# A change to a kernel

A Trainium2 kernel in raw Bass. Each change is traced through the code before it is run; then its result is given, and at the end why.

## The inputs

From the reference program:

~~~python
D_MODEL = 1024
BATCH = 1
SEQ = 512
DEPTH = 1
CHUNK = 64
EPS = 1e-6
A_HEADS = 8
A_KV_HEADS = 2
A_HEAD_DIM = 64
A_GROUP = A_HEADS // A_KV_HEADS
A_WINDOW = 128
A_WINDOW_CHUNKS = A_WINDOW // CHUNK
REL_BUCKETS = 32
REL_MAX_DIST = 128
B_HEADS = 4
B_KEY_DIM = 128
B_VAL_DIM = 128
B_CONV = 4
B_CONV_CH = 2 * B_HEADS * B_KEY_DIM + B_HEADS * B_VAL_DIM
MEM_LEN = 256
X_HEADS = 4
X_HEAD_DIM = 128
N_GROUPS = 4
EXPERTS_PER_GROUP = 8
N_EXPERTS = N_GROUPS * EXPERTS_PER_GROUP
TOP_K_IN_GROUP = 2
D_EXPERT = 256
IN_SIZES = (A_HEADS * A_HEAD_DIM, A_KV_HEADS * A_HEAD_DIM, A_KV_HEADS * A_HEAD_DIM,
            B_HEADS * B_KEY_DIM, B_HEADS * B_KEY_DIM, B_HEADS * B_VAL_DIM, B_HEADS * B_VAL_DIM,
            B_HEADS, B_HEADS, D_MODEL, D_MODEL)
IN_COLS = sum(IN_SIZES)
kernel_name = "hybrid_swa_gdn_hmoe_block"
~~~

The reference program's inputs, by name, type and shape:

~~~text
x: float32 [1, 512, 1024]
mem: float32 [1, 256, 1024]
rel_bias_table: float32 [32, 8]
norm_mix_g: float32 [1, 1024]
w_in: float32 [1, 1024, 4872]
a_sink: float32 [1, 8]
b_conv_w: float32 [1, 4, 1536]
b_A_log: float32 [1, 4]
b_dt_bias: float32 [1, 4]
b_norm_g: float32 [1, 128]
w_up_a: float32 [1, 512, 1024]
w_up_b: float32 [1, 512, 1024]
w_out: float32 [1, 1024, 1024]
norm_x_g: float32 [1, 1024]
norm_mem_g: float32 [1, 1024]
w_cq: float32 [1, 1024, 512]
w_ck: float32 [1, 1024, 512]
w_cv: float32 [1, 1024, 512]
w_co: float32 [1, 512, 1024]
norm_ffn_g: float32 [1, 1024]
w_group_router: float32 [1, 1024, 4]
b_group_router: float32 [1, 4]
w_expert_router: float32 [1, 1024, 32]
b_expert_router: float32 [1, 32]
w_exp_gate: float32 [1, 32, 1024, 256]
w_exp_up: float32 [1, 32, 1024, 256]
w_exp_down: float32 [1, 32, 256, 1024]
norm_final_g: float32 [1024]
~~~

## The kernel

This version passes the check below. Parts that the changes do not touch are left out, as marked.

~~~python
import itertools
from contextlib import ExitStack
import numpy as np
import concourse.bass as bass
from concourse import mybir
F32 = mybir.dt.float32
F32R = mybir.dt.float32r
I32 = mybir.dt.int32
ALU = mybir.AluOpType
ACT = mybir.ActivationFunctionType
AX = mybir.AxisListType.X
P = 128
T = 512
NT = T // P
D = 1024
KD = D // P
EPS = 1e-6
A_HEADS, A_DIM, WIN = 8, 64, 64
# ... lines 19 to 23 left out
NM = MEM // P
# ... lines 25 to 34 left out
LEVELS = [1, 2, 4, 8, 16, 32, 64]
BANKS = 8
TURN = 32
RING = 3
# ... lines 39 to 42 left out
DEEP = 3
LAG = 4
BIG = 1e30
C_AQ, C_AK, C_BQ, C_BZ, C_AB, C_GA, C_GB = 0, 512, 768, 2304, 2816, 2824, 3848
# ... lines 47 to 92 left out
def job_order():
    jobs = [("vec",)] + [("hT", "mix", t, q) for t in range(NT) for q in range(2)]
    jobs += [("z", 0, 0), ("z", 0, 1), ("conv", 0)]
    for i in range(1, 12):
# ... lines 97 to 99 left out
        if i >= 3 and i - 3 < 8:
            jobs.append(("ss", i - 3))
    jobs += [("ab_k",), ("z", 1, 0), ("ab",), ("z", 1, 1), ("gcum",)]
    jobs += [("ak",), ("av",)] + [("aq", j) for j in range(4)]
    def chunk_pair(a, b):
        out = []
        for kind in ("G", "kk", "qk", "tA", "tk", "tAT", "tv"):
            out += [(kind, a), (kind, b)]
# ... lines 108 to 112 left out
        for c in (a, b):
            out += [("u", c)] + [("o1", c)] * (c > 0) + [("S", c)] * (c < NT - 1) + [("o2", c)]
        return out
    delta = chunk_pair(0, 1) + chunk_pair(2, 3)
    pieces = [("gp", f, kk) if kk < KD - 1 else ("ga", f) for f in range(8) for kk in range(KD)]
    for job in delta:
        jobs.append(job)
        for _ in range(pieces_after(job)):
            jobs += pieces[:1]
            pieces = pieces[1:]
# ... lines 123 to 137 stand in the diff
    tail = [("xv", 0), ("xp", 2), ("xv", 1), ("co", 0), ("xp", 3), ("xv", 2), ("T", 0), ("co", 1), ("rt", 0),
            ("xv", 3), ("T", 1), ("co", 2), ("rt", 1), ("pos", 0), ("T", 2)]
    for stage, t in tail:
        if stage in ("xv", "rt", "pos"):
            jobs.append((stage, t))
        else:
            jobs += [("hT", "ffn", t, q) if stage == "T" else (stage, t, q) for q in range(2)]
# ... lines 145 to 158 stand in the diff
    k = job[0]
    if k == "conv":
        return [("w_in", C_BQ + 256 * (job[1] // 2))]
    if k == "z":
        return [("w_in", C_BZ + 256 * job[1])]
    if k == "aq":
        return [("w_in", C_AQ + 128 * (job[1] // 2))]
    if k in ("ak", "av"):
        return [("w_in", C_AK)]
    if k in ("gp", "ga"):
        return [("w_in", C_GA + 256 * (job[1] // 2))]
    if k == "gb":
# ... lines 171 to 178 stand in the diff
        return [("cv", 256 * job[1])]
    if k == "cq":
        return [("cq", 256 * (job[1] // 2))]
    if k == "co":
        return [("co", 512 * job[2])]
    return []
def program(nc, x, mem, rel_bias_table, norm_mix_g, w_in, a_sink, b_conv_w, b_A_log, b_dt_bias, b_norm_g,
            w_up_a, w_up_b, w_out, norm_x_g, norm_mem_g, w_cq, w_ck, w_cv, w_co, norm_ffn_g,
            w_group_router, b_group_router, w_expert_router, b_expert_router,
            w_exp_gate, w_exp_up, w_exp_down, norm_final_g, consts, dest_ids, pad_list, out):
    jobs = job_order()
    at = {job: n for n, job in enumerate(jobs)}
    nth = {}
    for who in ("act", "dve"):
        for n, job in enumerate(j for j in jobs if emptied_by(j) == who):
            nth[job] = n + 1
    xmax_count, xsum_count, sums_after, count = {}, {}, {}, 0
    for hp in range(2):
        for t in range(NT):
            job = ("xs", t, hp)
            xmax_count[job] = count = count + 1
            sums_after[job] = [("xs", t - 1, hp)] * (t > 0) + [job] * (t == NT - 1)
# ... lines 201 to 203 left out
    for job in jobs:
# ... lines 205 to 208 left out
    place = {c: n for n, c in enumerate(chunks)}
    first_use = {}
    for job in jobs:
        for c in chunks_of(job):
            first_use.setdefault(c, job)
# ... lines 214 to 220 stand in the diff
        split_at[said.get(c) or first_use[split_chunks[m - 1]]] = m
    def before_part(m):
        return split_chunks[m - 2] if m >= 2 else None
    bank_index, before_in_bank, held, turn_no = {}, {}, {}, 0
    for n, job in enumerate(jobs):
# ... lines 226 to 231 stand in the diff
        before_in_bank[job] = held.get(bank_index[job])
        held[bank_index[job]] = job
    bias_rows = nc.dram_tensor("bias_rows", (A_HEADS, WIN, BIAS_W), F32, kind="Internal").ap()
    h_rows = nc.dram_tensor("h_rows", (T, D), F32, kind="Internal").ap()
    slot_dest = nc.dram_tensor("slot_dest", (SLOTS, 1), I32, kind="Internal").ap()
    y_half = nc.dram_tensor("y_half", (2 * 2 * T, D // 2), F32, kind="Internal").ap()
    with ExitStack() as ctx:
# ... lines 239 to 243 left out
        xres = sb("xres", [P, NT, D])
        with nc.sbuf_tensor("y_hi", [P, KD, T], F32R) as y_hi:
            pass
        hT = sb("hT", [P, KD, T])
        rows = sb("rows", [P, 2, D])
# ... lines 249 to 257 left out
        with nc.sbuf_tensor("arena", [P, arena_words], F32) as arena:
# ... lines 259 to 307 left out
        cv = arena[:, 15360:16384].rearrange("p (m c) -> p m c", m=NM)
        hT_flat = hT[:, :, :].rearrange("p k t -> p (k t)")
        x_row = [hT_flat[:, D * t:D * t + D] for t in range(NT)]
# ... lines 311 to 331 left out
        squares, var, rstd, newton = cut(20), cut(32), cut(32), cut(32)
# ... lines 333 to 349 left out
        before = cut(160, "p (t e) -> p t e", t=NT + 1)
# ... lines 351 to 375 left out
        lead_in, lead_hi, diag_ready = sem("lead_in"), sem("lead_hi"), sem("diag_ready")
        mem_in = sem("mem_in")
        gains_in = sem("gains_in")
        chunk_in = [sem(f"chunk_in{i}") for i in range(RING)]
        w_hi, w_lo = sem("w_hi"), sem("w_lo")
        h_hi_ready = {k: sem("h_hi_" + k) for k in ("mix", "x", "y", "m", "ox")}
        h_lo_ready = {k: sem("h_lo_" + k) for k in ("mix", "x", "y", "m")}
# ... lines 383 to 385 left out
        squared = sem("squared")
        rstd_ready = sem("rstd_ready")
        rows_ready = sem("rows_ready")
# ... lines 389 to 440 left out
            def after(ins, s=own):
                ins.then_inc(s, 1)
                eng.wait_ge(s, count(s))
# ... lines 444 to 447 left out
        def job_done(eng, job):
            eng.wait_ge(done, at[job] + 1)
        def job_empty(eng, job):
            eng.wait_ge(emptied[emptied_by(job)], nth[job])
        def chunk(c):
            return ring[:, place[c] % RING, :]
# ... lines 454 to 467 left out
        def landed(c):
# ... lines 469 to 481 left out
        def zs_of(job):
            _, n, tp = job
# ... lines 484 to 489 left out
        NORM_TILES = {"mix": 0, "mem": NT, "x": NT + NM}
        HALF = P // 2
# ... lines 492 to 495 left out
        first = [
# ... lines 497 to 501 left out
        small = [
# ... lines 503 to 505 left out
            (w_ab[:, :, 0:8], w_in[0, :, C_AB:C_AB + 8].rearrange("(k p) c -> p k c", p=P)),
# ... lines 507 to 514 left out
        FIRST, SMALL, LATE = 16 * len(first), 16 * len(small), 16 * len(late)
# ... lines 516 to 520 left out
                with eng.Fori(0, EXPERTS, 1) as e:
                    yield r, e, r * EXPERTS + e - EXPERTS
        block = ctx.enter_context(nc.Block())
        def chunk_source(c, lo):
# ... lines 525 to 531 stand in the diff
            w = arena[:, b * EW:(b + 1) * EW] if b < UNROLL - 1 else ring[:, :, :].rearrange("p r w -> p (r w)")
            return [w[:, 0:KD * FE].rearrange("p (k f) -> p k f", k=KD),
                    w[:, KD * FE:2 * KD * FE].rearrange("p (k f) -> p k f", k=KD),
                    w[:, 2 * KD * FE:EW].rearrange("p (k n) -> p k n", k=2)]
        def expert_sources(e):
            pick = bass.ds(e, 1) if not isinstance(e, int) else slice(e, e + 1)
# ... lines 538 to 541 left out
        def _(sp):
            for t in range(NT):
                sp.dma_start(xres[:, t, :], x[0, t * P:(t + 1) * P, :]).then_inc(x_in[t], 16)
            def load_part(b, i):
                sp.dma_start(expert_parts(b)[i], expert_sources(b)[i]).then_inc(w_loaded[b], 16)
            for n, c in enumerate(chunks):
                if n >= RING:
                    chunk_free(sp, chunks[n - RING])
                if n == 0:
                    lead_dst, lead_src = chunk(c).rearrange("p (k c) -> p k c", k=KD), w_in[0, :, c[1]:c[1] + 256].rearrange("(k p) c -> p k c", p=P)
                    sp.dma_start(lead_dst[:, 0:4], lead_src[:, 0:4]).then_inc(lead_in, 16)
                for v, j in itertools.product(range(2), range(2)) if interleaved(c) else []:
                    dst = chunk(c).rearrange("p (k j v c) -> p k j v c", j=2, v=2, c=HALF)[:, :, j, v, :]
# ... lines 555 to 561 stand in the diff
                if n == RING - 1:
                    for dst, src in small:
                        sp.dma_start(dst, src).then_inc(small_in, 16)
                if n == RING + 1:
                    for dst, src in late:
                        sp.dma_start(dst, src).then_inc(late_in, 16)
                if n == place[("w_in", C_GB + 768)]:
                    job_done(sp, ("o2", NT - 1))
                    sp.dma_start(mem_rows, mem[0].rearrange("(t p) d -> p t d", p=P)).then_inc(mem_in, 16)
                if n == place[("ub", 512)]:
# ... lines 572 to 578 stand in the diff
                if n == place[("co", 0)]:
                    job_done(sp, ("ck", 1))
                    for i in range(3):
                        load_part(1, i)
            job_done(sp, ("cq", X_HEADS - 1))
# ... lines 584 to 588 left out
            job_done(sp, ("xs", NT - 1, 1))
            load_part(2, 0)
            job_done(sp, ("xv", NT - 1))
            load_part(2, 1)
            job_done(sp, ("co", NT - 1, 1))
# ... lines 594 to 613 left out
            with sp.If(most > CAP):
                sp.wait_ge(down_done, EXPERTS)
                sp.wait_ge(listed, 16 * 2 * NT)
                for r, e, n in rounds(sp):
                    sp.wait_ge(more_down, n + 1)
                    for lo in (0, CAP):
                        sp.dma_start(y_all[lo:lo + CAP, :], slot_dest.rearrange("(s e) o -> s (e o)", e=EXPERTS)[bass.ds(r * CAP, CAP), :]).then_inc(more_idx_in, 16)
                    for part, src in zip(expert_parts(UNROLL - 1), expert_sources(e)):
                        sp.dma_start(part, src).then_inc(more_w, 16)
# ... lines 623 to 629 left out
            for t in range(NT):
                sp.wait_ge(*((early_fin, t + 1) if t < 2 else (fin_ready, t - 1)))
                sp.dma_start(out[0, t * P:(t + 1) * P, :], xres[:, t, :]).then_inc(out_done, 16)
            sp.wait_ge(out_done, 16 * NT)
        @block.gpsimd
        def _(pool):
            after, _, _, _ = steps(pool, step["pool"])
            after(pool.memset(w_ab[:, :, 8:32], 0.0), ab_clear)
            after(pool.memset(neg_half, -0.5))
            def low_part(m):
# ... lines 640 to 642 left out
                pool.wait_ge(chunk_in[place[c] % RING], landed(c))
                pool.wait_ge(w_hi, m + 1)
                low, full, high = [by_row(tile)[:, :, split_columns(c)] for tile in (low_of_chunk(c), chunk(c), high_of_chunk(c).bitcast(F32))]
                after(pool.tensor_tensor(low, full, high, ALU.subtract), w_lo)
            def low_of_hT(phase, t):
                pool.wait_ge(h_hi_ready[phase], 2 * t + 2)
# ... lines 649 to 651 left out
            for half, ready in enumerate((lead_hi, w_hi)):
                s = slice(half * CHUNK_W // 2, (half + 1) * CHUNK_W // 2)
                pool.wait_ge(ready, 1)
# ... lines 655 to 658 left out
            for job in jobs:
# ... lines 660 to 662 left out
                if job == ("z", 0, 0):
                    pool.wait_ge(squared, NT)
# ... lines 665 to 696 left out
                if k == "xs":
                    _, t, hp = job
# ... lines 699 to 701 left out
                if k == "co" and c == 1:
                    n = 10 + job[1]
                    v, y, y2 = var[:, n:n + 1], rstd[:, n:n + 1], newton[:, n:n + 1]
                    pool.wait_ge(squared, n + 1)
# ... lines 706 to 711 left out
                if k == "rt":
# ... lines 713 to 719 left out
                    pool.dma_start(h_rows[c * P:(c + 1) * P, :], x_row[c]).then_inc(hrow_out[c % 2], 16)
# ... lines 721 to 727 left out
            def gather(i, b):
                if not isinstance(i, int) or i * UNROLL + b >= DEEP:
                    pool.wait_ge(turned, i * UNROLL + (b + 1 - DEEP))
                pool.tensor_copy(idx[b][0:CAP, :], column(idx_all, slice(0, CAP), i, b)).then_inc(idx_set, 1)
# ... lines 732 to 739 left out
            def put(i, b):
                e1 = i * UNROLL + (b + 1)
                pool.tensor_copy(y_idx[b], column(y_all, slice(0, P), i, b)).then_inc(put_set, 1)
# ... lines 743 to 796 left out
        def _(pe):
            def chunk_here(c):
                pe.wait_ge(chunk_in[place[c] % RING], landed(c))
# ... lines 800 to 803 left out
            def split_sums(o, pairs, count=None, place=0):
                count = count or len(pairs)
                for n, ((l_hi, l_lo), (r_hi, r_lo)) in enumerate(pairs, place):
                    pe.matmul(o, l_hi, r_hi, start=(n == 0), stop=False)
                    pe.matmul(o, l_hi, r_lo, start=False, stop=False)
                    ins = pe.matmul(o, l_lo, r_hi, start=False, stop=(n == count - 1))
                return ins
            def w_parts(c, kk, lo, n, k=KD):
                start = kk * (CHUNK_W // k) + lo
                return [part[:, start:start + n] for part in (high_of_chunk(c), low_of_chunk(c))]
            def y_parts(kk):
                return y_hi[:, kk, :], y_lo[:, kk, :]
            def h_parts(kk, columns=slice(0, T)):
                return h_hi[:, kk, columns], h_lo[:, kk, columns]
            def wide(c, k=KD):
                return chunk(c).rearrange("p (k c) -> p k c", k=k)
            def emit(job):
                k, o = job[0], bank_of(job)
                oh4 = o.rearrange("p (h l) -> p h l", h=4)
                for c in chunks_of(job) if job != ("z", 0, 0) else []:
                    if split(job):
                        pe.wait_ge(w_hi, part_of[c] + 1)
# ... lines 826 to 828 left out
                c0 = chunks_of(job)[0] if chunks_of(job) else None
# ... lines 830 to 835 left out
                if k == "hT":
                    _, phase, t, q = job
# ... lines 838 to 847 left out
                    else:
                        pe.wait_ge(rows_ready, NORM_TILES[phase] - NT + t + 1)
                    for j in range(4):
                        source = mem_rows[:, t] if phase == "mem" else rows[:, t % 2]
# ... lines 852 to 878 left out
                if job == ("z", 0, 0):
                    pe.wait_ge(w_hi, 1)
                    for t in range(2):
                        to, tok = o[:, 256 * t:256 * t + 256], slice(t * P, (t + 1) * P)
                        pe.wait_ge(h_hi_ready["mix"], 2 * t + 2)
                        for h_of, w_of in ((h_hi, 0), (h_hi, 1), (h_lo, 0)):
                            if h_of is h_lo:
                                pe.wait_ge(h_lo_ready["mix"], t + 1)
# ... lines 887 to 893 left out
                if k == "z":
                    if job == ("z", 0, 1):
                        pe.wait_ge(h_hi_ready["mix"], 2 * NT)
                        pe.wait_ge(h_lo_ready["mix"], NT)
# ... lines 898 to 910 left out
                if k == "sc":
                    _, t, g = job
# ... lines 913 to 916 left out
                    first = t * P - WIN if t else 0
# ... lines 918 to 926 left out
                if k == "pt":
                    _, t, g = job
# ... lines 929 to 949 left out
                if k in ("G", "kk", "qk", "tA", "tk", "tAT", "tv", "w", "u", "o1", "o2", "S", "ty", "P", "PX"):
# ... lines 951 to 982 left out
                    for h in range(B_HEADS):
                        pairs = {
# ... lines 985 to 992 left out
                            "o2": lambda: [(w["aqk"][:, h], u_sb[:, h])],
                            "S": lambda: [(w["kd"][:, h], u_sb[:, h])],
                        }
                        turn = {"tA": lambda: w["x"][:, h], "tAT": lambda: w["a"][:, h], "tk": lambda: qkv[:, 4 + h, tok],
                                "tv": lambda: qkv[:, 8 + h, tok], "ty": lambda: zs[:, c, h]}
                        if k in turn:
                            ins = pe.transpose(oh4[:, h], turn[k](), ident)
# ... lines 1000 to 1002 left out
                if k in ("ua", "ub"):
                    f = job[1]
                    if f == 0:
                        for sems in (h_hi_ready, h_lo_ready):
# ... lines 1007 to 1022 stand in the diff
                        ins = sums(o[:, MEM * i:MEM * i + MEM], [(wide(chunks_of(job)[0])[:, kk, P * i:P * i + P], memT[:, kk, :]) for kk in range(KD)])
                    return ins
                if k == "cv":
                    job_empty(pe, ("hT", "mem", NM - 1, 1))
                    for m in range(NM):
                        ins = sums(o[:, 256 * m:256 * m + 256], [(memT[:, kk, m * P:(m + 1) * P], wide(c0)[:, kk, :]) for kk in range(KD)])
                    return ins
                if k == "cq":
                    h = job[1]
                    pe.wait_ge(h_hi_ready["x"], 2 * NT)
                    pe.wait_ge(h_lo_ready["x"], NT)
                    pe.wait_ge(pool_lo_ready["x"], NT)
                    return split_sums(o, [(w_parts(c0, kk, P * (h % 2), P), h_parts(kk)) for kk in range(KD)])
                if k == "xs":
                    _, t, hp = job
                    job_empty(pe, ("cq", 2 * hp + 1))
                    job_empty(pe, ("ck", hp))
# ... lines 1040 to 1043 left out
                if k == "xp":
                    _, t, hp = job
# ... lines 1046 to 1056 left out
                if k == "co":
                    _, t, n = job
# ... lines 1059 to 1061 left out
                if k == "rt":
                    t = job[1]
                    job_empty(pe, ("hT", "ffn", t, 1))
# ... lines 1065 to 1075 left out
                if k == "ls":
                    for t in range(NT):
                        pe.wait_ge(list_ready, t + 1)
                        pe.wait_ge(dest_ready, t + 1)
                        for j in range(2):
                            for lo in (0, CAP):
                                ins = pe.matmul(o[lo:lo + CAP, 0:EXPERTS], at_slot[j][:, t, :], dest_of[j][:, t, :],
                                                start=(t == 0 and j == 0), stop=(t == NT - 1 and j == 1), skip_group_check=True)
                    return ins
                if k == "most":
                    pe.wait_ge(before_ready, NT)
# ... lines 1087 to 1093 stand in the diff
                emit(job if job[0] != "sc" else ("sc", job[1], job[2] - 2)).then_inc(done, 1)
            for job in held.values():
                job_empty(pe, job)
            def turn(b, s):
                pe.sem_inc(turning, 1)
                for kk in range(KD):
                    src = xg[:, b % DEEP, :].rearrange("p (d k) -> p k d", k=KD)[:, kk, :]
                    ins = pe.transpose(bank[:, 0, CAP * kk:CAP * kk + CAP], src, ident[0:CAP, 0:CAP])
                ins.then_inc(s, 1)
            def turn_rows(i, b):
                pe.wait_ge(gathered[b], 16 * i + 16)
                turn(b, turned)
            def gate_up(b, x, s):
                gate, up, _ = expert_parts(b)
                for kk in range(KD):
                    for half in range(2):
                        for n, w in enumerate((gate, up)):
                            ins = pe.matmul(bank[CAP * half:CAP * half + CAP, 1, P * n:P * n + P], xgT[:, x, kk, :],
                                            w[:, kk, P * half:P * half + P], start=(kk == 0 and n == 0), stop=(kk == KD - 1),
# ... lines 1113 to 1139 left out
            with pe.If(most > CAP):
                pe.sem_inc(more_down, 1)
                pe.wait_ge(y_sb, EXPERTS + 2)
                for r, e, n in rounds(pe):
                    pe.wait_ge(more_gathered, n * 16 + 16)
                    turn(0, more_turned)
# ... lines 1146 to 1154 left out
        def _(act):
            after, _, _, _ = steps(act, step["act"])
            def copy(o, i, s, scale=1.0):
                after(nc.scalar.activation(o, i, ACT.Copy, scale=scale), s)
            for dst, src in first:
                act.dma_start(dst, src).then_inc(first_in, 16)
            def high_part(m):
                c = split_chunks[m]
                parts_free(act, m)
                act.wait_ge(chunk_in[place[c] % RING], landed(c))
                copy(*(by_row(tile)[:, :, split_columns(c)] for tile in (high_of_chunk(c), chunk(c))), w_hi)
            def high_of_hT(phase, t):
# ... lines 1167 to 1199 stand in the diff
                oh4 = o.rearrange("p (h l) -> p h l", h=4)
                c = job[-1]
                if job in split_at:
                    high_part(split_at[job])
                mine = emptied_by(job) == "act"
                if mine:
                    job_done(act, job)
                e = emptied["act"]
                if k == "o2":
                    act.wait_ge(o_raw, c + 1)
                    for h in range(B_HEADS):
                        n = 4 * c + h
                        after(nc.scalar.activation(oh4[:, h], o_sb[c][:, h], ACT.Square, accum_out=o_stat[:, n:n + 1]), e if h == 3 else step["act"])
# ... lines 1213 to 1215 left out
                if job == ("conv", 8):
                    act.wait_ge(bias_out, 16)
                    act.wait_ge(bias_clear, 1)
                    for lo in (0, WIN):
                        src = bass.AP(tensor=bias_rows.tensor, offset=bias_rows.offset + WIN - 1,
                                      ap=[[BIAS_W - 1, WIN], [WIN * BIAS_W, A_HEADS], [1, 2 * WIN]])
                        act.dma_start(bias[lo:lo + WIN, :, lo:lo + 2 * WIN], src).then_inc(bias_in, 16)
# ... lines 1223 to 1259 left out
                if k == "sc" and c == 3:
# ... lines 1261 to 1263 left out
                    for h in range(A_HEADS):
                        after(nc.scalar.activation(s[:, h], s[:, h], ACT.Exp, bias=stat[:, 8 + h:9 + h], accum_out=sums8[:, h:h + 1]))
                    after(nc.scalar.activation(stat[:, 0:8], stat[:, 0:8], ACT.Exp), p_exp)
                if k == "pt":
# ... lines 1268 to 1270 left out
                    else:
                        copy(pt_prev[HALF:P, 4 * (g - 2):4 * (g - 2) + 4, :], oh4[HALF:P], e)
                if k == "pv":
# ... lines 1274 to 1279 left out
                if k == "w":
                    copy(work["w"][:, c % 2], oh4, e, scale=-1.0)
                if k == "u":
# ... lines 1283 to 1289 stand in the diff
                        job_done(act, ("hT", "mem", NM - 1, 1))
                    copy(y_hi[:, 4 * n:4 * n + 4, :], y, h_hi_ready["y"])
                if k == "ua":
                    act.wait_ge(merged_ready, c + 1)
                    copy(h_hi[:, c, :], gate_a[:, c, :], h_hi_ready["m"])
# ... lines 1295 to 1307 stand in the diff
                    _, t, hp = job
                    act.wait_ge(xmax_ready, xmax_count[job])
                    if t == 0 and hp == 0:
                        act.wait_ge(h_lo_ready["x"], NT)
                        act.wait_ge(pool_lo_ready["x"], NT)
                    for i in range(2):
                        h, so = 2 * hp + i, 16 * t
                        ins = nc.scalar.activation(prob[t][:, h, :], o[:, MEM * i:MEM * i + MEM], ACT.Exp, bias=xstat[:, so + 4 + h:so + 5 + h],
                                                   accum_out=xstat[:, so + 8 + h:so + 9 + h])
                        after(ins, e if i else step["act"])
                if k == "xp":
                    if job[1] >= 2 and c == 0:
                        job_done(act, ("xv", job[1] - 2))
                    copy(probT[job[1] % 2][:, 2 * c:2 * c + 2, :, :].rearrange("p h m t -> p (h m) t"), oh4, e)
                if k == "xv":
                    job_done(act, job)
                    copy(h_hi[:, 0:4, c * P:(c + 1) * P], oh4, h_hi_ready["ox"])
                if k == "co" and c == 1:
                    t = job[1]
                    job_empty(act, job)
                    after(nc.scalar.activation(x_row[t], xres[:, t, :], ACT.Square, accum_out=squares[:, 10 + t:11 + t]), squared)
                if job[:2] == ("hT", "ffn"):
                    _, _, t, q = job
# ... lines 1331 to 1341 left out
            def act_experts(i, count):
                for b in range(count):
                    e1, y = i * UNROLL + b + 1, b % DEEP
                    act.wait_ge(gu_done, e1)
                    nc.scalar.activation(gate_th, bank[:, 1, 0:P], ACT.Tanh, scale=0.5).then_inc(gth_ready, 1)
# ... lines 1347 to 1349 left out
                    nc.scalar.activation(ysb[:, y, :], bank[:, 4 + b % 2, :], ACT.Copy).then_inc(y_sb, 1)
# ... lines 1351 to 1357 left out
            with act.If(most > CAP):
# ... lines 1359 to 1361 left out
                for r, e, n in rounds(act):
                    act.wait_ge(more_gu, n + 1)
                    nc.scalar.activation(gate_th, bank[:, 1, 0:P], ACT.Tanh, scale=0.5).then_inc(more_gth, 1)
                    act.wait_ge(more_down, n + 2)
                    nc.scalar.activation(ysb[:, 0, :], bank[:, 4, :], ACT.Copy).then_inc(more_y, 1)
# ... lines 1367 to 1376 left out
        def _(dve):
            after, mark, tell, counted = steps(dve, step["dve"])
            tt, ts, stt = nc.vector.tensor_tensor, nc.vector.tensor_scalar, nc.vector.scalar_tensor_tensor
# ... lines 1380 to 1388 left out
            def rms(base, n, s=None):
                dve.wait_ge(squared, base + n)
# ... lines 1391 to 1402 left out
            def silu(i):
                dve.wait_ge(th_ready, i + 1)
                after(stt(out=qkv[:, i, :], in0=conv_th[:, i % 2, :], scalar=1.0, in1=conv_y[:, i % 2, :], op0=ALU.add, op1=ALU.mult), silu_ready)
            def low_of_hT(phase, t):
                dve.wait_ge(h_hi_ready[phase], 2 * t + 1)
                s = (slice(0, P), slice(0, 4), slice(t * P, (t + 1) * P))
                after(tt(h_lo[s], hT[s], h_hi[s].bitcast(F32), ALU.subtract), h_lo_ready[phase])
            for job in jobs:
# ... lines 1411 to 1418 left out
                if job == ("gb", 1):
                    job_empty(dve, ("o2", NT - 1))
# ... lines 1421 to 1424 left out
                    rsqrt(o_scale, o_stat, 16)
                    after(tt(o_scale, o_scale, s_q, ALU.mult))
                    for ch, h in itertools.product(range(NT), range(B_HEADS)):
# ... lines 1428 to 1434 stand in the diff
                if k == "vec":
                    after(nc.vector.tensor_copy(cols, o[:, 0:4 * KD + 48]), e)
                    dve.wait_ge(e, 1)
# ... lines 1438 to 1440 left out
                if k == "hT" and mine:
                    _, phase, t, q = job
                    dst = (memT if phase == "mem" else hT)[:, 4 * q:4 * q + 4, t * P:(t + 1) * P]
                    after(tt(dst, oh4, gcol[phase][:, 4 * q:4 * q + 4].rearrange("p (h o) -> p h o", o=1).to_broadcast([P, 4, P]), ALU.mult), e)
                    if phase != "mem":
                        if t and q == 1:
                            low_of_hT(phase, t - 1)
                        if t == NT - 1 and q == 1:
                            low_of_hT(phase, t)
                if k == "conv":
                    y = conv_y[:, c % 2, :]
                    after(ts(y, o, tap(c, 0), None, ALU.mult))
                    for s in range(1, 4):
                        ins = stt(out=y[:, s:T], in0=o[:, 0:T - s], scalar=tap(c, s), in1=y[:, s:T], op0=ALU.mult, op1=ALU.add)
# ... lines 1455 to 1504 left out
                if k == "sc":
                    _, t, g = job
# ... lines 1507 to 1527 left out
                if k in ("kk", "qk"):
                    b, dst, dec = c % 2, *(("x", "a") if k == "kk" else ("aqk", "e"))
# ... lines 1530 to 1546 left out
                if k in ("P", "PX"):
                    b, width = job[1] % 2, LEVELS[job[2]]
# ... lines 1549 to 1568 left out
                if k == "o2":
                    job_done(dve, job)
# ... lines 1571 to 1581 left out
                if k in ("ua", "ub"):
                    job_empty(dve, ("g" + k[1], c))
                    g = (gate_a if k == "ua" else gate_b)[:, c, :]
                    after(stt(out=g, in0=g, scalar=1.0, in1=o, op0=ALU.add, op1=ALU.mult), e)
                    if k == "ua":
                        dve.wait_ge(e, nth[job])
                        dve.wait_ge(e, nth[("ub", c)])
                        after(tt(g, g, gate_b[:, c, :], ALU.add), merged_ready)
                        for kk in [c - 1] * (c > 0) + [c] * (c == KD - 1):
# ... lines 1591 to 1604 stand in the diff
                if k == "xv":
                    dve.wait_ge(h_hi_ready["ox"], c + 1)
                    s = (slice(0, P), slice(0, 4), slice(c * P, (c + 1) * P))
                    after(tt(h_lo[s], oh4, h_hi[s].bitcast(F32), ALU.subtract), e)
                if k == "cv":
                    after(nc.vector.tensor_copy(cv[:, :, 256 * c:256 * c + 256], o.rearrange("p (m c) -> p m c", m=NM)), e)
                if k == "ck":
                    after(nc.vector.tensor_copy(ckT[:, 2 * c:2 * c + 2, :], o.rearrange("p (h m) -> p h m", h=2)), e)
# ... lines 1613 to 1619 stand in the diff
                    job_done(dve, job)
                    after(nc.vector.tensor_reduce(xstat[:, 16 * t + 4 + 2 * hp:16 * t + 6 + 2 * hp], o.rearrange("p (h m) -> p h m", h=2), AX, ALU.max, negate=True), xmax_ready)
                    for summed in sums_after[job]:
# ... lines 1623 to 1625 left out
                if k == "co":
                    _, t, n = job
                    xs = xres[:, t, 512 * n:512 * n + 512]
                    after(tt(xs, xs, o, ALU.add), e)
                if k == "rt":
# ... lines 1631 to 1633 left out
                    job_done(dve, job)
                    r = rstd[:, 10 + c:11 + c]
                    after(stt(out=l_g[:, c, 0:GROUPS], in0=o[:, 0:GROUPS], scalar=r, in1=b_grp, op0=ALU.mult, op1=ALU.add))
                    after(stt(out=l_e[:, c, :], in0=o[:, GROUPS:36], scalar=r, in1=b_exp, op0=ALU.mult, op1=ALU.add))
# ... lines 1638 to 1736 left out
~~~

## The check

Each version is built for the chip and then run in the instruction-level simulator with its race detector on. The run must end, and the outputs must be finite and agree with the reference within bounds. A version can fail by a data race, a semaphore race, a deadlock, NaN or inf, wrong values, a read of memory that it has not written, or a refusal by the build. The simulator fills memory that was never written with NaN and refuses most reads of bytes that still belong to an earlier tile.

## Change 1, to the kernel above

~~~diff
--- before.py
+++ after.py
@@ -123,15 +123,16 @@
     jobs += pieces
     sc = [[("sc", t, 0), ("sc", t, 2), ("sc", t, 1), ("sc", t, 3)] for t in range(NT)]
     pt = [[("pt", t, g) for g in range(4 if t else 2)] for t in range(NT)]
-    jobs += sc[0] + [("gb", 0)] + sc[1] + [("gb", 1), ("gb", 2)] + [("ty", c) for c in range(NT)] + pt[0] + sc[2] + [("gb", 3), ("pv", 0)]
-    jobs += pt[1] + sc[3] + [("gb", 4), ("pv", 1)] + pt[2] + [("gb", 5), ("pv", 2)] + pt[3] + [("gb", 6), ("pv", 3), ("gb", 7)]
+    jobs += sc[0] + [("gb", 0)] + sc[1] + [("gb", 1), ("gb", 2)] + pt[0] + sc[2] + [("gb", 3), ("pv", 0)]
+    jobs += pt[1] + sc[3] + [("gb", 4)] + [("ty", c) for c in range(NT)] + [("pv", 1)] + pt[2] + [("gb", 5), ("pv", 2), ("gb", 6)]
+    jobs += pt[3] + [("gb", 7), ("pv", 3)]
     jobs += [("hT", "mem", t, q) for t in range(NM) for q in range(2)]
     jobs += [("cv", 0), ("cv", 1)]
     for half in range(2):
         jobs += [(k, f) for k in ("ub", "ua") for f in range(4 * half, 4 * half + 4)]
-    jobs += [("wo", q, tp) for q in range(4) for tp in range(2)]
+    jobs += [(k, n, t) for n in range(2) for k in ("wp", "wo") for t in range(NT)]
     turn = [[("hT", "x", t, q) for q in range(2)] for t in range(NT)]
-    jobs += [("ck", 0)] + turn[0] + turn[1] + turn[2] + turn[3] + [("ck", 1)]
+    jobs += turn[0] + turn[1] + [("ck", 0)] + turn[2] + turn[3] + [("ck", 1)]
     for hp in range(2):
         jobs += [("cq", 2 * hp)] + [("xp", t, 0) for t in range(2)] * hp + [("cq", 2 * hp + 1)] + [("xs", t, hp) for t in range(NT)]
     jobs += [("xp", 0, 1), ("xp", 1, 1)]
@@ -145,14 +146,15 @@
     jobs += [("co", 3, 0), ("rt", 2), ("pos", 1), ("co", 3, 1), ("pos", 2), ("hT", "ffn", 3, 0), ("hT", "ffn", 3, 1), ("rt", 3), ("pos", 3)]
     jobs += [("ls",), ("most",)]
     return jobs
+PARTIAL = ("gp", "wp")
 SOFTMAX_AT = {("gb", 1): 0, ("sc", 2, 0): 1, ("sc", 3, 0): 2, ("gb", 5): 3}
 ON_ACT = {"o2", "tAT", "w", "u", "ty", "ga", "gb", "pt", "pv", "aq", "ak", "av", "cq", "xs", "xp"}
 def split(job):
-    return job[0] in ("conv", "z", "ak", "aq", "gp", "ga", "gb", "ua", "ub", "wo", "cq", "co")
+    return job[0] in ("conv", "z", "ak", "aq", "gp", "ga", "gb", "ua", "ub", "wp", "wo", "cq", "co")
 def low_in_place(c):
     return c[0] in ("ua", "ub") or c == ("wo", 0) or (c[0] == "w_in" and (c[1] < C_BQ or c[1] >= C_GA))
 def emptied_by(job):
-    if job[0] == "gp":
+    if job[0] in PARTIAL:
         return None
     return "act" if job[0] in ON_ACT or job[:2] == ("hT", "ffn") else "dve"
 def chunks_of(job):
@@ -171,8 +173,8 @@
         return [("w_in", C_GB + 256 * (job[1] // 2))]
     if k in ("ua", "ub"):
         return [(k, 512 * (job[1] // 4))]
-    if k == "wo":
-        return [("wo", 256 * job[1])]
+    if k in ("wp", "wo"):
+        return [("wo", 2 * job[1] + (k == "wo"))]
     if k == "ck":
         return [("ck", 256 * job[1])]
     if k == "cv":
@@ -214,7 +216,7 @@
     split_chunks = [c for c in chunks if split(first_use[c])]
     part_of = {c: m for m, c in enumerate(split_chunks)}
     split_at = {}
-    said = {("ub", 0): ("cv", 0), ("co", 512): ("xv", 0)}
+    said = {("w_in", C_GB + 256): ("o2", NT - 1), ("ub", 0): ("cv", 0), ("co", 512): ("xv", 0)}
     for n, job in enumerate((("P", 0, 1), ("PX", 0, 5), ("P", 2, 1), ("PX", 2, 5))):
         said["w_in", C_GA + 256 * (n + 1)] = job
     for m, c in enumerate(split_chunks[1:], 1):
@@ -226,6 +228,8 @@
         gates = at["gp", 0, 0] <= n <= at["ga", 7]
         if job[0] in ("gp", "ga"):
             bank_index[job] = BANKS - 1
+        elif job[0] == "wo":
+            bank_index[job] = bank_index["wp", job[1], job[2]]
         else:
             turn_no = (turn_no + 1) % (BANKS - 1 if gates else BANKS)
             bank_index[job] = turn_no
@@ -525,7 +529,10 @@
             kind, c0 = c
             if kind == "ua":
                 return w_up_a[0, 4 * lo:4 * lo + 256, c0:c0 + 512].rearrange("(k p) c -> p k c", p=HALF)
-            w, width = {"w_in": (w_in, 256), "ub": (w_up_b, 512), "wo": (w_out, 256), "ck": (w_ck, 256),
+            if kind == "wo":
+                rows_of, columns_of = slice(512 * (c0 % 2), 512 * (c0 % 2) + 512), slice(512 * (c0 // 2), 512 * (c0 // 2) + 512)
+                return w_out[0, rows_of, columns_of].rearrange("(k p) c -> p k c", p=P)[lo:lo + HALF]
+            w, width = {"w_in": (w_in, 256), "ub": (w_up_b, 512), "ck": (w_ck, 256),
                         "cv": (w_cv, 256), "cq": (w_cq, 256), "co": (w_co, 512)}[kind]
             return w[0, :, c0:c0 + width].rearrange("(k p) c -> p k c", p=P)[lo:lo + HALF]
         def expert_parts(b):
@@ -555,7 +562,7 @@
                     src = w_in[0, :, c[1] + 256 * v + HALF * j:c[1] + 256 * v + HALF * j + HALF].rearrange("(k p) c -> p k c", p=P)
                     sp.dma_start(dst, src).then_inc(chunk_in[n % RING], 16)
                 for lo in (0, HALF) if not interleaved(c) else []:
-                    dst, src = chunk(c)[lo:lo + HALF, :].rearrange("p (k c) -> p k c", k=4 if c[0] in ("ua", "ub", "co") else 8), chunk_source(c, lo)
+                    dst, src = chunk(c)[lo:lo + HALF, :].rearrange("p (k c) -> p k c", k=4 if c[0] in ("ua", "ub", "wo", "co") else 8), chunk_source(c, lo)
                     if n == 0:
                         dst, src = dst[:, 4:KD], src[:, 4:KD]
                     sp.dma_start(dst, src).then_inc(chunk_in[n % RING], 16)
@@ -572,7 +579,7 @@
                     job_done(sp, ("pt", NT - 1, 3))
                     for t in range(NT):
                         sp.dma_start(xres[:, t, :], x[0, t * P:(t + 1) * P, :]).then_inc(x_in[t], 16)
-                if n == place[("wo", 768)]:
+                if n == place[("wo", 3)]:
                     sp.wait_ge(merged_ready, KD)
                     for i in range(3):
                         load_part(0, i)
@@ -1007,16 +1014,12 @@
                             pe.wait_ge(sems["y"], 1 if k == "ub" else 2)
                     off, first = P * (f % 4), 0 if k == "ua" else 4
                     return split_sums(o, [(w_parts(c0, kk, off, P, 4), y_parts(first + kk)) for kk in range(4)])
-                if k == "wo":
-                    _, q, tp = job
-                    for i in range(2):
-                        t = 2 * tp + i
-                        def merged_parts(kk):
-                            if (q, tp, i) == (0, 0, 0):
-                                pe.wait_ge(h_lo_ready["m"], kk + 1)
-                            return h_parts(kk, slice(t * P, (t + 1) * P))
-                        ins = split_sums(o[:, 256 * i:256 * i + 256], ((merged_parts(kk), w_parts(c0, kk, 0, 256)) for kk in range(KD)), KD)
-                    return ins
+                if k in ("wp", "wo"):
+                    _, n, t = job
+                    first = 4 if k == "wo" else 0
+                    if n == 0 and t == 0:
+                        pe.wait_ge(h_lo_ready["m"], first + 4)
+                    return split_sums(o, [(h_parts(first + kk, slice(t * P, (t + 1) * P)), w_parts(c0, kk, 0, 512, 4)) for kk in range(4)], KD, first)
                 if k == "ck":
                     job_empty(pe, ("hT", "mem", NM - 1, 1))
                     for i in range(2):
@@ -1087,7 +1090,7 @@
                     return sums(o[:, 0:EXPERTS], [(const(K_ONES), before[:, NT, :])])
                 raise AssertionError(job)
             for n, job in enumerate(jobs):
-                if before_in_bank[job] and before_in_bank[job][0] != "gp":
+                if before_in_bank[job] and before_in_bank[job][0] not in PARTIAL:
                     job_empty(pe, before_in_bank[job])
                 if job[0] == "sc" and job[2] < 2:
                     continue
@@ -1167,33 +1170,31 @@
                 for q in range(2):
                     job_empty(act, ("hT", phase, t, q))
                     copy(h_hi[:, 4 * q:4 * q + 4, t * P:(t + 1) * P], hT[:, 4 * q:4 * q + 4, t * P:(t + 1) * P], h_hi_ready[phase])
+            def scaled_rows(phase, t, source):
+                base = NORM_TILES[phase]
+                act.wait_ge(rstd_ready, {"mem": 1, "x": 2 + t // 2}[phase])
+                if t >= 2:
+                    job_done(act, ("hT", phase, t - 2, 1))
+                dst = rows[:, t % 2, :] if phase != "mem" else source
+                after(nc.scalar.activation(dst, source, ACT.Copy, scale=rstd[:, base + t:base + t + 1]), rows_ready)
             def norm_rows(phase, tiles, source):
                 base = NORM_TILES[phase]
-                for t in range(tiles) if phase != "x" else []:
+                for t in range(tiles):
                     dst = rows[:, t % 2, :] if phase != "mem" else o_flat
                     if phase == "mix":
                         act.wait_ge(x_in[t], 16)
                     after(nc.scalar.activation(dst, source(t), ACT.Square, accum_out=squares[:, base + t:base + t + 1]), squared)
                 if phase == "mix":
                     lead = chunk(split_chunks[0])
-                    for half, (landed, n, ready) in enumerate(((lead_in, 16, lead_hi), (chunk_in[0], 32, w_hi))):
+                    for half, (landed_on, n, ready) in enumerate(((lead_in, 16, lead_hi), (chunk_in[0], 32, w_hi))):
                         s = slice(half * CHUNK_W // 2, (half + 1) * CHUNK_W // 2)
-                        act.wait_ge(landed, n)
+                        act.wait_ge(landed_on, n)
                         copy(w_high[:, 0, s], lead[:, s], ready)
                     for t in range(tiles):
                         high_of_hT(phase, t)
                     return
                 for t in range(tiles):
-                    act.wait_ge(rstd_ready, {"mem": 1, "x": 2 + t // 2}[phase])
-                    if t >= 2:
-                        job_done(act, ("hT", phase, t - 2, 1))
-                    dst = rows[:, t % 2, :] if phase != "mem" else source(t)
-                    after(nc.scalar.activation(dst, source(t), ACT.Copy, scale=rstd[:, base + t:base + t + 1]), rows_ready)
-                    if phase != "mem" and t >= 2:
-                        high_of_hT(phase, t - 2)
-                if phase != "mem":
-                    high_of_hT(phase, tiles - 2)
-                    high_of_hT(phase, tiles - 1)
+                    scaled_rows(phase, t, source(t))
             norm_rows("mix", NT, lambda t: xres[:, t, :])
             for n, job in enumerate(jobs):
                 k, o = job[0], bank_of(job)
@@ -1283,7 +1284,7 @@
                     copy(u_sb[:, :, :], oh4, e)
                 if k == "ty":
                     copy(ybT[:, :, c * P:(c + 1) * P], oh4, e)
-                if job in (("gb", 4), ("cv", 0)):
+                if job in (("gb", 6), ("cv", 0)):
                     n, y, need = (0, yaT, ("pv", NT - 1)) if k == "cv" else (1, ybT, ("ty", NT - 1))
                     job_empty(act, need)
                     if n == 0:
@@ -1295,13 +1296,19 @@
                 if job == ("gb", 5):
                     act.wait_ge(mem_in, 16)
                     norm_rows("mem", NM, lambda t: mem_rows[:, t])
-                if k == "wo" and job[1] == 3:
+                if k == "wo" and job[1] == 1:
+                    base = NORM_TILES["x"]
+                    if c == 2:
+                        scaled_rows("x", 0, xres[:, 0, :])
                     job_empty(act, job)
-                    for t in (2 * c, 2 * c + 1):
-                        base = NORM_TILES["x"]
-                        after(nc.scalar.activation(rows[:, t % 2, :], xres[:, t, :], ACT.Square, accum_out=squares[:, base + t:base + t + 1]), squared)
-                    if c == 1:
-                        norm_rows("x", NT, lambda t: xres[:, t, :])
+                    after(nc.scalar.activation(x_row[c], xres[:, c, :], ACT.Square, accum_out=squares[:, base + c:base + c + 1]), squared)
+                    if c == 2:
+                        scaled_rows("x", 1, xres[:, 1, :])
+                    for t in (2, 3) if c == 3 else ():
+                        scaled_rows("x", t, xres[:, t, :])
+                        high_of_hT("x", t - 2)
+                    for t in (2, 3) if c == 3 else ():
+                        high_of_hT("x", t)
                 if k == "cq":
                     copy(cqT[:, c, :], o, e, scale=float(P) ** -0.5)
                 if k == "xs":
@@ -1428,7 +1435,7 @@
                         n = 4 * ch + h
                         ins = stt(out=zs[:, ch, h], in0=o_sb[ch][:, h], scalar=o_scale[:, n:n + 1], in1=zs[:, ch, h], op0=ALU.mult, op1=ALU.mult)
                         mark(ins) if h < 3 else after(ins, y_ready)
-                if job == ("wo", 3, 1):
+                if job == ("wo", 1, 2):
                     rms(NORM_TILES["x"], 2, rstd_ready)
                 if mine and k != "rt":
                     job_done(dve, job)
@@ -1591,14 +1598,14 @@
                             dve.wait_ge(h_hi_ready["m"], kk + 1)
                             after(tt(h_lo[:, kk, :], gate_a[:, kk, :], h_hi[:, kk, :].bitcast(F32), ALU.subtract), h_lo_ready["m"])
                 if k == "wo":
-                    _, q, tp = job
-                    xs = xres[:, 2 * tp:2 * tp + 2, 256 * q:256 * q + 256]
-                    for t in (2 * tp, 2 * tp + 1) if q == 0 else ():
+                    _, n, t = job
+                    if n == 0:
                         dve.wait_ge(x_in[t], 32)
-                    after(stt(out=xs, in0=o.rearrange("p (t c) -> p t c", t=2), scalar=0.5, in1=xs, op0=ALU.mult, op1=ALU.add), e)
-                    if (q, tp) == (3, 1):
+                    xs = xres[:, t, 512 * n:512 * n + 512]
+                    after(stt(out=xs, in0=o, scalar=0.5, in1=xs, op0=ALU.mult, op1=ALU.add), e)
+                    if (n, t) == (1, 3):
                         rms(NORM_TILES["x"] + 2, 2, rstd_ready)
-                if job in (("gb", 4), ("cv", 0)):
+                if job in (("gb", 6), ("cv", 0)):
                     n, y = (0, yaT) if k == "cv" else (1, ybT)
                     dve.wait_ge(h_hi_ready["y"], 2 - n)
                     after(tt(y_lo[:, 4 * n:4 * n + 4, :], y, y_hi[:, 4 * n:4 * n + 4, :].bitcast(F32), ALU.subtract), h_lo_ready["y"])
@@ -1613,7 +1620,7 @@
                 if job == ("cv", 0):
                     dve.wait_ge(late_in, LATE)
                     after(tt(w_rt[:, :, :], w_rt[:, :, :], gcol["ffn"].rearrange("p (k o) -> p k o", o=1).to_broadcast([P, KD, 36]), ALU.mult), w_rt_ready)
-                if k == "gb" and c == 6:
+                if k == "gb" and c == 5:
                     rms(NORM_TILES["mem"], NM, rstd_ready)
                 if k == "xs":
                     _, t, hp = job
~~~

### Trace

1. Hunks in order.
- Job list: `ty` moves behind `("gb", 4)`; `gb 6` goes before `pt[3]`, `gb 7` before `pv 3`; `wo` becomes `wp`/`wo` over (n, t); `ck 0` goes behind `turn[1]`.
- `PARTIAL`, `split`, `emptied_by`, `chunks_of`: `wp` is split, emptied by nobody, and chunks are `("wo", 0..3)`.
- `said`: chunk `C_GB + 256` is split at `("o2", 3)`.
- Banks: `wo` takes its `wp` bank.
- SP: a wo chunk is 512 rows by 512 columns, viewed with k=4; the expert load sits at `place[("wo", 3)]`.
- PE: four-term half sums; waits on `h_lo_ready["m"]`; the bank wait skips `PARTIAL`.
- ACT: `scaled_rows`, squares into `x_row[c]`, x rows at `wo 1 *`; y copy at `gb 6`.
- DVE: first x rms at `("wo", 1, 2)`, evacuation of 512 columns, y_lo at `gb 6`, mem rms at `gb 5`.

2. Shapes. `2 * job[1] + (k == "wo")` gives chunk 0 for wp n=0, 1 for wo n=0, 2 and 3 for n=1. The source takes rows `512 * (c0 % 2)` and columns `512 * (c0 // 2)`. Each half DMA is [64, 4, 512] on both sides. `w_parts(c0, kk, 0, 512, 4)` starts at 512*kk within 2048. For wp, `first` is 0 and k-tiles 0..3 pair with rows 0..511; for wo, 4..7 pair with rows 512..1023. The product is complete.

3. PSUM group. wp runs `enumerate(pairs, 0)`: start at n=0, no stop. wo runs from 4: no start, stop at n=7. The output is 512 fp32, one 2 KiB bank. Could another start clear the bits between them? wp 0 0..3 take four successive banks b..b+3, wo 0 t reuses them without advancing `turn_no`, and wp 1 t takes b+4..b+7. No foreign job enters a bank in between. The Trainium skill's PSUM page says that a matmul without `first_mm` adds where the bit is set, which is this case.

4. Bank release. For wo, `before_in_bank` is wp, which is in `PARTIAL`, so no `job_empty` lookup on None. `held` ends at wo, so hT x waits on wo 0 t being emptied by DVE. wp is absent from `nth` but counted in `at` and in `done`. Counts agree.

5. Merged operand. wp 0 0 waits `h_lo_ready["m"]` at 4, wo 0 0 at 8. DVE increments once per kk in order, each after `h_hi_ready["m"], kk + 1`. Both halves exist before each first read.

6. Split schedule near the output projection. Chunk wo 1 is split at wp 0 0, wo 2 at wo 0 0, wo 3 at wp 1 0, cq 0 at wo 1 0. For cq 0, the ring slot is that of wo 3 (ck 0 and ck 256 lie between), and ACT at wo 1 0 waits until PE finishes wp 1 3, the last use of wo 2, and until cq 0 has landed. Does PE need ACT for that? The part of wo 3 was split at wp 1 0, and the banks are emptied by DVE. DVE at `("wo", 1, 2)` waits for squares 0 and 1 from ACT, but PE's wo 1 2 and 1 3 follow wp in their banks and need no emptying. PE finishes wp 1 3, SP loads cq 0 once the low part of wo 3 is made, and ACT goes on. There is no cycle.

7. Split of `C_GB + 256` at o2 3. Two parts back is `C_GA + 768`, last used by ga 7. If ga 7 comes after o2 3, ACT waits there for it. Since `C_GA + 1024` equals `C_GB`, that chunk is split at ("PX", 2, 5), so order is kept. A cycle would need ga 6 after o2 3, as bank 7 then needs ACT. `pieces_after` is left out; all 64 pieces are interleaved with two chunk pairs and only a remainder is appended. The printed lines show no such cycle.

8. x statistics. ACT squares 0 and 1 after wo 1 0 and 1 1 are emptied; mix and mem made 6, so `squared` reaches 8. DVE's rms at wo 1 2 needs 6+2=8, then empties wo 1 2. ACT at wo 1 2 first waits `rstd_ready` 2, given before that emptying; no circle. Squares 2 and 3 bring 10, met by DVE's rms after wo 1 3; `rstd_ready` 3 releases rows 2 and 3.

9. Square output in `x_row[c]`, which lies in hT, an alias of y_hi. Readers of y_hi are the ua/ub matmuls, finished before wo 1 c completes on PE. The next writer is DVE's hT x evacuation. rows_ready for x 0 comes before squares 2 and 3, so could the evacuation overlap them? DVE's own rms wait for 10 after wo 1 3 stands before its hT x turn, which closes it.

10. Rows ring. `scaled_rows` 2 waits `("hT", "x", 0, 1)` done before rewriting rows[0]; tile 3 waits for x 1 1. `high_of_hT` 0 and 1 follow, then 2 and 3, counts 2, 4, 6, 8. DVE's low part of tile 0 runs after x 1 1 is evacuated and needs h_hi count 1; ACT supplies it before needing tile 1. ck 0 between turns is emptied by DVE, and its chunk needs only wo 1 free.

11. y and ty. ACT at gb 6 waits ty 3, its own earlier work; DVE at gb 6 waits `h_hi_ready["y"]` 1. zs is kept longer; mem_rows was already loaded unordered with ty in the old order, from o2 3 on. But ybT is now read at gb 6, after ACT squares mem rows into `o_flat` at gb 5; formerly at gb 4, before it. Do `o_flat` and ybT share words? The layout is left out. mem rms at DVE gb 5 meets ACT's two squares of gb 5, and comes earlier than before.

12. Expert load at wo 3. It waits for chunk wo 0 free and `merged_ready` 8. Formerly wo 0's first job waited for all 8 lows; now freeing wo 0 implies only 4. So the last gate_a reads by ACT and DVE may still be running. If arena words 0..6143 hold gate_a this is a race; the layout is left out, while the explicit wait names the merge, the last read of gate_b.

13. Weighing. No printed line yields a certain fault. The riskiest accesses are the expert load of step 12 and the `o_flat` write of step 11, each turning on unseen layout. For the riskiest printed access, squares into `x_row`, the `squared` wait in `rms(NORM_TILES["x"] + 2, 2, rstd_ready)` closes it. The forecast is a pass, with a data race next in line.

Verdict before the run: it passes the check (chance of passing: 70 in 100).

### Result

The version passed the check. It also gave the right result on a Trainium2 chip.

## Why change 1 passed

A near version deadlocked:

~~~text
DeadlockException: Deadlock detected!
simulate(): machine quiescent with 8 timeline(s) still parked — deadlock:
  Core 0: ACT waits for DVE, DVE waits for ACT.
  The program has branches, so an instruction said to be still to come may never run.
  Core 0: ACT is stuck at I-5476 (Activation, kernel.py:1179): rstd_ready (Sem132) is 0 and must be >= 1. DVE I-6904 (TensorScalarPtr, kernel.py:1395) would add 1, but comes 13 instructions after I-6879, where DVE is stuck; 2 more instructions would add to it.
[cut]
~~~

From that version to this one:

~~~diff
--- before.py
+++ after.py
@@ -1621,5 +1621,5 @@
                     dve.wait_ge(late_in, LATE)
                     after(tt(w_rt[:, :, :], w_rt[:, :, :], gcol["ffn"].rearrange("p (k o) -> p k o", o=1).to_broadcast([P, KD, 36]), ALU.mult), w_rt_ready)
-                if k == "gb" and c == 6:
+                if k == "gb" and c == 5:
                     rms(NORM_TILES["mem"], NM, rstd_ready)
                 if k == "xs":
~~~

The change could most easily have broken between ACT and DVE around the `mem` normalisation. At `("gb", 5)` ACT runs `norm_rows("mem", ...)`: it squares two tiles, then `scaled_rows` waits for `rstd_ready` 1. The change also moves the y split from `("gb", 4)` to `("gb", 6)` on both engines. ACT's `y_hi` copy, which gives the first `h_hi_ready["y"]`, therefore now comes after that wait.

`if k == "gb" and c == 5:` keeps this right. DVE computes the statistics before it reaches `dve.wait_ge(h_hi_ready["y"], 2 - n)` at `("gb", 6)`. The `rms` needs `squared` 4 + 2 = 6, and ACT has given that before it waits.

The near version differs only by `c == 6`. In DVE's body for that job the y_lo block stands above the `rms`. DVE then waits for ACT's y copy while ACT waits for `rstd_ready`. The message shows ACT stuck with `rstd_ready` at 0 and the increment 13 instructions after DVE's I-6879. It does not name DVE's wait; `h_hi_ready["y"]` is likely.

In the kernel before the change, `c == 6` was safe because the y split ran at `("gb", 4)`. The deciding rule, from the code: each engine runs its stream in order, so an increment must not stand behind a wait that the waiting engine satisfies later.

The trace in hindsight. The forecast was right. Steps 3, 5, 8 and 9 carried it, with correct counts. Step 9 was incomplete where it named the readers of y_hi: DVE's y_lo subtractions at `("gb", 6)` and `("cv", 0)` read it too. They come before the ua matmuls, which wait for `h_lo_ready["y"]` 2, so the conclusion stands. Step 11 came nearest the real risk: it matched the `mem` rms with ACT's two squares, but did not set it against the y split at `gb 6`, so the need for `c == 5` went unexplained. Steps 7, 11 and 12 touched left-out lines: `pieces_after` and the arena layout. The result shows no failure from the `o_flat` write or the expert load in the checked run. It does not show whether the layout or an unseen wait keeps them safe.

To carry over. When work is moved to a later job on two engines that signal each other, list every increment that now stands behind the moved wait on one engine. Check that the other engine does not need one of them before it reaches its own moved part.
